# A change to a kernel

A Trainium2 kernel in raw Bass. Each change is traced through the code before it is run; then its result is given, and at the end why.

## The inputs

From the reference program:

~~~python
D_MODEL = 1024
BATCH = 1
SEQ = 512
DEPTH = 1
HEAD_DIM = 64
ATTN_HEADS = 8
ATTN_W = ATTN_HEADS * HEAD_DIM
CONV_W = 256
MEM_HEADS = 4
MEM_W = MEM_HEADS * HEAD_DIM
MIX_W = ATTN_W + CONV_W + MEM_W
N_MEM = 256
DILATED_PATTERNS = ((128, 1), (512, 4), (2048, 16))
ROPE_THETA = 500000.0
ROT_DIM = HEAD_DIM // 4
CONV_K = 31
FFN_CONV_K = 3
D_FF = 2816
IN_COLS = 3 * ATTN_W + 2 * CONV_W + MEM_W
SPLITS = (ATTN_W, 2 * ATTN_W, 3 * ATTN_W, 3 * ATTN_W + 2 * CONV_W)
NORM_EPS = 1e-6
NEG_INF = -1e30
DEPTH_2 = 2
FOX_HEADS = 8
NSA_HEADS = 8
NSA_KV_HEADS = 2
NSA_GROUP = NSA_HEADS // NSA_KV_HEADS
CMP_BLOCK = 32
CMP_STRIDE = 16
CMP_HIDDEN = 4 * HEAD_DIM
SEL_BLOCK = 64
SEL_TOPK = 16
WINDOW = 512
Q_BLOCK = 128
ROPE_DIM = HEAD_DIM // 4
D_FF_2 = 4 * D_MODEL
RMS_EPS = 1e-6
FORGET_BIAS_INIT = 3.0
FORCE_SCORE = 1e6
NEG_BIG = -1e30
FOX_W = FOX_HEADS * HEAD_DIM
NSA_W = NSA_HEADS * HEAD_DIM
KV_W = NSA_KV_HEADS * HEAD_DIM
D_IN = sum(SPLITS_2)
def setup_inputs(seed=0):
    out = dict(first_inputs(seed))
    for name, value in second_inputs(seed + 1).items():
        if name != "x":
            out[name + "_2"] = value
    return out
def setup_inputs(seed=0):
    import zlib
    import numpy as np
    out = dict(_drawn_inputs(seed))
    spreads = {}
    factors = {'mix_norm_g': 6.98,
     'mem_norm_g': 8.0,
     'q_norm_g': 8.0,
     'k_norm_g': 8.0,
     'mq_norm_g': 8.0,
     'mk_norm_g': 8.0,
     'conv_dw_b': 4.167,
     'conv_ln_g': 6.126,
     'conv_ln_b': 7.287,
     'ffn_norm_g': 3.717,
     'ffn_dw_b': 3.722,
     'norm_mix_2': 7.44,
     'b_forget_2': 5.378,
     'cmp_pos_2': 8.0,
     'cmp_b1_2': 8.0,
     'cmp_b2_2': 8.0,
     'norm_mlp_2': 3.831,
     'norm_final_2': 2.867}
    for name, (base, spread) in spreads.items():
        noise = np.random.default_rng([zlib.crc32(name.encode()), seed]).standard_normal(out[name].shape)
        drawn = base * np.exp(spread * noise) if base else spread * noise
        out[name] = __import__('jax').numpy.asarray(drawn.astype(out[name].dtype))
    for name, factor in factors.items():
        out[name] = (out[name] * factor).astype(out[name].dtype)
    return out
~~~

## The kernel

This version passes the check below. Parts that the changes do not touch are left out, as marked.

~~~python
import numpy as np
import concourse.bass as bass
from concourse import mybir
from contextlib import ExitStack
P = 128
S = 512
D = 1024
DC = D // P
HD = 64
NMEM = 256
CONV_K, CONV_W = 31, 256
HALO = CONV_K // 2
FF1, FF2 = 2816, 4096
LAYERS = 2
CMP_LEN, CMP_STEP = 32, 16
NCMP = (S - CMP_LEN) // CMP_STEP + 1
EPS = 1e-6
BIG = 1e30
TT = S // P
RING = 3
# ... lines 21 to 45 left out
def build(nc, xT, memT, positions, wstream, params, fconst, bconst, lncount, trig2, out):
# ... lines 47 to 50 left out
    with ctx:
# ... lines 52 to 55 left out
        def sem(name):
            return ctx.enter_context(nc.semaphore(name))
        w_raw = at("w_raw", [RING, 1024], f32, 0)
        w_hi = at("w_hi", [RING, 1024], f32r, 12 * KIB)
        w_lo = at("w_lo", [RING, 1024], f32r, 24 * KIB)
# ... lines 61 to 64 left out
        T = R + 88 * KIB
# ... lines 66 to 129 left out
        hid_hi = at("hid_hi", [16, S], f32r, R)
        hid_lo = at("hid_lo", [16, S], f32r, R + 32 * KIB)
        sq = at("sq", [2, S], f32, T)
        rt = at("rt", [S], f32, T + 4 * KIB)
        ri = at("ri", [S], f32, T + 6 * KIB)
        tmp = at("tmp", [3, S], f32, T + 8 * KIB)
        t1 = at("t1", [S], f32, T + 14 * KIB)
        acc = t1
# ... lines 138 to 142 left out
        yout = at("yout", [DC, S], f32, 52 * KIB)
        Q = T + 16 * KIB
# ... lines 145 to 148 left out
        bc = at("bc", [5 * P + 4 * 248 + 8 * P], bf16, Q)
# ... lines 150 to 157 left out
        ident, rot, headmean, mean1024, mean256 = (fc[:, i * P:(i + 1) * P] for i in range(5))
# ... lines 159 to 161 left out
        identb, causal = bc[:, 0:P], bc[:, P:5 * P]
        cmask = bc[:, 5 * P:5 * P + 4 * 248].rearrange("p (t n) -> p t n", t=4)
        headsel = bc[:, 5 * P + 4 * 248:].rearrange("p (h n) -> p h n", h=8)
        def pcol(name, i=0, n=1):
            a = PAR[name][0] + i
            return par[:, a:a + n]
        ps = [ctx.enter_context(nc.psum_tensor(f"bank{i}", [P, S], f32)) for i in range(8)]
        w_loaded = [sem(f"w_loaded{i}") for i in range(RING)]
        wake_set, zero_set, w_rounded, w_split, blocks_done = sem("wake_set"), sem("zero_set"), sem("w_rounded"), sem("w_split"), sem("blocks_done")
        x_loaded = [sem(f"x_loaded{n}") for n in range(4)]
        mem_loaded, par_loaded, mask_loaded, pos_loaded, lnc_loaded = (
            sem(n) for n in ("mem_loaded", "par_loaded", "mask_loaded", "pos_loaded", "lnc_loaded"))
        norm_sq, norm_sum, norm_rt, norm_hi, norm_lo = (
            sem(n) for n in ("norm_sq", "norm_sum", "norm_rt", "norm_hi", "norm_lo"))
        par_early, fc_loaded, norm_cols = sem("par_early"), sem("fc_loaded"), sem("norm_cols")
        norm_acc, norm_ri, norm_row = sem("norm_acc"), sem("norm_ri"), sem("norm_row")
        csc_kept, trig_scaled = sem("csc_kept"), sem("trig_scaled")
        rope_split, rot_rounded = sem("rope_split"), sem("rot_rounded")
        rs_kept, rs_applied, rope_in, gated = sem("rs_kept"), sem("rs_applied"), sem("rope_in"), sem("gated")
        act_took, dve_took, dve_chain, act_chain = (
            sem(n) for n in ("act_took", "dve_took", "dve_chain", "act_chain"))
        qk_sq, qk_sum, qk_var, qk_rt, qk_ri, qk_wide, qk_row, qk_raw, qk_final, rope_sum = (
            sem(n) for n in ("qk_sq", "qk_sum", "qk_var", "qk_rt", "qk_ri", "qk_wide", "qk_row", "qk_raw", "qk_final",
                             "rope_sum"))
        rotated, roped, v_turned, v_kept = sem("rotated"), sem("roped"), sem("v_turned"), sem("v_kept")
        trig_angle, trig_filled, trig_packed, trig_ready = (
            sem(n) for n in ("trig_angle", "trig_filled", "trig_packed", "trig_ready"))
        norm_gx, w1_took, w1_kept, w1_folded = sem("norm_gx"), sem("w1_took"), sem("w1_kept"), sem("w1_folded")
        scored, row_min, row_exp, row_sum, p_scaled, p_turned, p_kept, pv_done = (
            sem(n) for n in ("scored", "row_min", "row_exp", "row_sum", "p_scaled", "p_turned", "p_kept",
                             "pv_done"))
        conv_taps, ln_sum, ln_centred, ln_sq, ln_rt, ln_full, ln_hi, ln_lo = (
            sem(n) for n in ("conv_taps", "ln_sum", "ln_centred", "ln_sq", "ln_rt", "ln_full", "ln_hi", "ln_lo"))
        ln_ri, ln_row = sem("ln_ri"), sem("ln_row")
        o_hi, o_lo = sem("o_hi"), sem("o_lo")
        ff_lin, ff_silu, ff_full, ff_sq, ff_hi, ff_lo = (
            sem(n) for n in ("ff_lin", "ff_silu", "ff_full", "ff_sq", "ff_hi", "ff_lo"))
        mix_full, mix_rounded, mix_split = sem("mix_full"), sem("mix_rounded"), sem("mix_split")
        fg_turned, fg_abs, fg_exp, fg_log, fg_cum, fg_parts = (
            sem(n) for n in ("fg_turned", "fg_abs", "fg_exp", "fg_log", "fg_cum", "fg_parts"))
        cmp_full, cmp_out, cmp_biased, cmp_rot, cmp_kept = (
# ... lines 203 to 208 stand in the diff
                 "gg": "act", "add": "dve", "fg": "dve", "fu": "dve", "cp": "dve", "kz": "act",
                 "gate": "act", "qr": "dve", "kr": "dve", "cmp": "act", "w1": "w1", "sig": "dve",
                 "fox": "dve", "nsa": "dve", "relu": "dve"}
        def tile(kind, i, block, n, bank=None):
            who = TAKER[kind]
            taken[who] += 1
            tiles.append((kind, i, block, n, len(tiles) % 4 if bank is None else bank, who, taken[who]))
            return len(tiles) - 1
        IN1 = []
        for n, (kind, i) in enumerate(IN1_ORDER):
            IN1.append(tile(kind, i, B_IN1 + n, 1, n if n < 4 else (n - 4) % 3))
        QK = {t: e for e, t in enumerate(t for t in IN1 if tiles[t][0] in ("q", "k", "qm", "km"))}
        ROPE = {t: n for n, t in enumerate(t for t in IN1 if tiles[t][0] in ("q", "k"))}
        TURNED = {t: n for n, t in enumerate(t for t in IN1 if tiles[t][0] in ("v", "vm"))}
        def tokens(t):
            return NMEM if tiles[t][0] in ("km", "vm") else S
        OUT1 = [tile("add", m, B_OUT1 + m, 1) for m in range(DC)]
        UP1 = [tile(("fg", "fu")[i % 2], i // 2, B_UP1 + i, 1) for i in range(44)]
        DN1 = [tile("add", m, B_DOWN1 + DOWN1_BLOCKS * m, DOWN1_BLOCKS) for m in range(DC)]
# ... lines 228 to 231 left out
        LIN = []
        for l in range(LAYERS):
            o = B_L + l * LAYER_BLOCKS
            ph = {"in": [tile(k, i, o + IN2 + n, 1) for n, (k, i) in enumerate(HEAD2)]}
            for n, four in enumerate(TURN2):
                c = o + TURNS + 6 * n
                ph["in"].append(tile("w1", n, c, 4, 7))
                ph["in"] += [tile(k, i, c + (1, 2, 4, 5)[m], 1) for m, (k, i) in enumerate(four)]
            ph["cmp"] = [t for t in ph["in"] if tiles[t][0] == "w1"]
            ph["gates"] = [tile("sig", n, o + GATES + n, 1, 3) for n in range(16)]
            ph["mix"] = [[tile(k, m, o + BOTH + m, 1, 2 * (m % 3) + n) for n, k in enumerate(("fox", "nsa"))]
                         for m in range(DC)]
            ph["out"] = [tile("add", m, o + OUT2 + m, 1) for m in range(DC)]
            for half in range(2):
                u = o + UPDOWN + 32 * half
                ph[f"up{half}"] = [tile("relu", i, u + i, 1) for i in range(16)]
                ph[f"down{half}"] = [tile("add", m, u + 16 + 2 * m, 2) for m in range(DC)]
            LIN.append(ph)
        def idx_of_rope(t):
            return tiles[t][1] + (4 if tiles[t][0] == "kr" else 0)
        def filled(t):
            return tiles[t][2] + tiles[t][3]
        def took(t):
# ... lines 255 to 260 stand in the diff
            return (DC - 2) * n + max(n - 2, 0)
        NORM_AFTER = {2: OUT1, 3: DN1, 4: LIN[0]["out"], 5: LIN[0]["down1"], 6: LIN[1]["out"], 7: LIN[1]["down1"]}
        SCALED = {}
        for t in IN1[0:4] + UP1 + [t for ph in LIN for t in ph["in"] if tiles[t][0] in ("gate", "kz", "cmp", "v")]:
            SCALED[t] = len(SCALED) + 1
        NORM_G = {0: "mix_g", 1: "mem_g", 2: "ffn_g", 3: "norm_mix0", 4: "norm_mlp0", 5: "norm_mix1",
                  6: "norm_mlp1", 7: "norm_final"}
        U1 = ([("b1", 2 * p + r, t) for p in range(4) for t in range(TT) for r in range(2)]
              + [("mem", 2 * p + r, t) for p in range(2) for t in range(TT) for r in range(2)])
# ... lines 270 to 279 left out
        def width(u):
            kind, _, t = units[u][:3]
# ... lines 282 to 300 left out
        def group_output(u):
            _, h, t = units[u][:3]
# ... lines 303 to 314 left out
        def _(sp):
            sp.dma_start(w_raw[:, 0, :], wstream[0]).then_inc(w_loaded[0], 16)
            for n in range(4):
                sp.dma_start(x[:, 2 * n:2 * n + 2, :], xT[:, 2 * n:2 * n + 2, :]).then_inc(x_loaded[n], 16)
            for s in range(1, RING):
                sp.dma_start(w_raw[:, s, :], wstream[s]).then_inc(w_loaded[s], 16)
            sp.dma_start(mem_x[:, :, :], memT).then_inc(mem_loaded, 16)
            def load(slot, b, unsplit_before=False):
                if unsplit_before:
                    sp.wait_ge(blocks_done, b + (1 - RING))
                else:
                    sp.wait_ge(w_split, b + (1 - RING))
                sp.dma_start(w_raw[:, slot, :], wstream[b]).then_inc(w_loaded[slot], 16)
            for b in range(RING, SINES_AT):
                load(b % RING, b)
            sp.wait_ge(trig_packed, 1)
            sp.wait_ge(trig_filled, 2)
            for n, full in enumerate((sin1, cos1)):
                for row in (0, 8, 64, 72):
                    sp.dma_start(full[row:row + 8, :].rearrange("f (a j) -> f a j", a=16),
                                 trig[:, n, :]).then_inc(trig_ready, 16)
            for n, (b0, b1) in enumerate(RUNS):
                b0 = max(b0, SINES_AT)
                if n:
                    load(b0 % RING, b0, unsplit_before=True)
                    b0 += 1
                with sp.Fori(0, (b1 - b0) // RING) as turn:
                    for j in range(RING):
                        load((b0 + j) % RING, turn * RING + (b0 + j))
                for b in range(b0 + (b1 - b0) // RING * RING, b1):
                    load(b % RING, b)
                if b1 < NBLOCKS:
# ... lines 347 to 352 stand in the diff
                pool.wait_ge(w_loaded[slot], loads * 16)
                if not first:
                    pool.wait_ge(blocks_done, b + (1 - RING))
                nc.gpsimd.tensor_tensor(w_hi[:, slot, :], w_raw[:, slot, :], zeros,
                                        ALU.add).then_inc(w_rounded, 1)
                pool.wait_ge(w_rounded, b + 1)
                nc.gpsimd.tensor_tensor(w_lo[:, slot, :], w_raw[:, slot, :], w_hi[:, slot, :].bitcast(f32),
                                        ALU.subtract).then_inc(w_split, 1)
            nc.gpsimd.memset(zero[:, :], 0.0).then_inc(zero_set, 1)
            nc.gpsimd.memset(cos1[:, :], 1.0).then_inc(trig_filled, 1)
            nc.gpsimd.memset(sin1[:, :], 0.0).then_inc(trig_filled, 1)
            zeros = bass.AP(zero[:, :].tensor, zero[:, :].offset, [zero[:, :].ap[0], [0, 1024]])
            pool.wait_ge(zero_set, 1)
            for s in range(RING):
                split(s, 1, s, first=True)
            def split_run(b0, b1):
                with pool.Fori(0, (b1 - b0) // RING) as turn:
# ... lines 370 to 373 left out
            for n, (b0, b1) in enumerate(RUNS):
                split_run(b0, b1)
                if b1 < NBLOCKS:
                    with pool.Fori(0, 4) as turn:
                        for j in range(6):
                            slot, loads = (b1 + j) % RING, turn * 2 + ((b1 + j) // RING + 1)
                            if j in (0, 3):
                                pool.wait_ge(w_loaded[slot], loads * 16)
                                pool.wait_ge(w_split, turn * 6 + (b1 + j))
                                pool.sem_inc(w_rounded, 1)
                                pool.sem_inc(w_split, 1)
# ... lines 385 to 387 left out
        def _(pe):
            last_on_bank = {}
            def linear(t, hi, lo, cols_, chunks, ready=None, first_chunk=0, last=True, base=0, part=None):
                kind, i, block_, n, bank, _, _ = tiles[t]
                c0, c1 = part or (0, chunks)
                if c0 == 0:
                    if bank in last_on_bank:
                        pe.wait_ge(*took(last_on_bank[bank]))
                    last_on_bank[bank] = t
                for c in range(c0, c1):
                    b_, j = block_ + (c + base) // 8, (c + base) % 8
                    if j == 0 or c == 0:
                        pe.wait_ge(w_split, b_ + 1)
                    if ready is not None:
                        pe.wait_ge(ready[0], ready[1] + c + 1)
                    wh, wl = w_hi[:, b_ % RING, j * P:(j + 1) * P], w_lo[:, b_ % RING, j * P:(j + 1) * P]
                    a_h, a_l = hi[:, first_chunk + c, 0:cols_], lo[:, first_chunk + c, 0:cols_]
                    nc.tensor.matmul(ps[bank][:, 0:cols_], wh, a_h, start=c == 0, stop=False)
                    nc.tensor.matmul(ps[bank][:, 0:cols_], wh, a_l, start=False, stop=False)
# ... lines 407 to 412 stand in the diff
                pe.wait_ge(w_split, b_ + 1)
                for c in range(4 * q, 4 * q + 4):
                    rows, j = slice(64 * (c % 2), 64 * (c % 2) + 64), c % 4
                    mm = nc.tensor.matmul(ps[bank][rows, kv * 256:(kv + 1) * 256], cmp_g[:, kv, c, :],
                                          w_raw[:, b_ % RING, j * 256:(j + 1) * 256], start=c < 2, stop=c >= 14)
                mm.then_inc(blocks_done, 1)
            def fold_w1(l, kv):
                pe.wait_ge(w1_kept, 2 * l + kv + 1)
                for f in range(2):
                    a_ = P + (2 * kv + f) * 2 * NCMP
                    mm = nc.tensor.matmul(ps[4][:, a_:a_ + 2 * NCMP], w1sum[:, f * P:(f + 1) * P], fold,
                                          start=True, stop=True)
                mm.then_inc(w1_folded, 1)
            def norm_rows(n):
                pe.wait_ge(norm_acc, adds_before(n + 1))
                if n == 2:
                    pe.wait_ge(qk_final, len(QK))
                else:
                    pe.wait_ge(norm_rt, n)
                nc.tensor.matmul(ps[7][:, :], mean1024, acc[:, :], start=True, stop=True).then_inc(norm_sum, 1)
            def norm_mean_half(n, part, cols_=S):
                last = (DC - 1) % 2
                if part == 0:
                    pe.wait_ge(norm_acc, adds_before(n) + DC - 2)
                    if n == 1:
                        pe.wait_ge(rs_kept, 1)
                    elif n:
                        pe.wait_ge(norm_rt, n)
                else:
                    pe.wait_ge(norm_sq, DC * (n + 1))
                src = (sq if n != 1 else sqm)[:, last, :] if part else (acc if n != 1 else accm)[:, :]
                for t in range(cols_ // P):
                    mm = nc.tensor.matmul(ps[7][:, t:t + 1], src[:, t * P:(t + 1) * P], mean1024[:, 0:1],
                                          start=part == t == 0, stop=part == 1 and t == cols_ // P - 1)
                return mm
# ... lines 448 to 456 stand in the diff
                    col = ri[:, t:t + 1]
                    mm = nc.tensor.matmul(ps[7][:, t * P:(t + 1) * P], bass.AP(col.tensor, col.offset, [col.ap[0], [0, P]]),
                                          ident, start=True, stop=True)
                mm.then_inc(norm_row, 1)
            def linear_pair(ta, tb, ready, n=None):
                for c in range(DC):
                    linear(ta, hn_hi, hn_lo, S, DC, ready, part=(c, c + 1))
                    linear(tb, hn_hi, hn_lo, S, DC, part=(c, c + 1))
                    if n is not None and c == 3:
                        norm_rows(n)
            def turn_tile(src, bank, n, rows=P):
                for t in range(n):
                    mm = nc.tensor.transpose(ps[bank][:, t * rows:(t + 1) * rows], src[0:rows, t * P:(t + 1) * P],
                                             ident[0:rows, 0:rows])
                return mm
            def rotate(n, src, cols_=S):
# ... lines 473 to 476 left out
                nc.tensor.matmul(ps[5][:, 0:cols_], rot, src, start=True, stop=True).then_inc(rotated, 1)
# ... lines 478 to 481 left out
            def scores(i, u0, freed, n=2):
                kind = units[i][0]
                for u in range(i, i + n):
                    _, h, t = units[u][:3]
# ... lines 486 to 494 left out
                for u in range(i, i + n):
                    _, h, t = units[u][:3]
# ... lines 497 to 507 left out
                    mm = nc.tensor.matmul(s_bank(u)[:, 0:w], q_, k_, start=kind != "fox", stop=True)
                    mm.then_inc(scored, 1)
            def turn(j, u0):
                for u in (j, j + 1):
# ... lines 512 to 514 left out
                    for c in range(width(u) // P):
                        mm = nc.tensor.transpose(ps[4 + u % 2][:, c * P:(c + 1) * P],
                                                 prow[:, u % 4, c * P:(c + 1) * P], ident)
                    mm.then_inc(p_turned, 1)
            def values(j):
                kind, _, t = units[j][:3]
# ... lines 521 to 524 left out
                for c in range(n):
                    for u in (j, j + 1):
# ... lines 527 to 532 left out
                        mm = nc.tensor.matmul(ps[6][rows, 0:P], v_, pT[:, u % 4, c * P:(c + 1) * P],
                                              start=c == 0, stop=c == n - 1)
                mm.then_inc(pv_done, 1)
            def group_values(j):
# ... lines 537 to 542 left out
                for c in range(t2 + 1):
                    for r in range(2):
# ... lines 545 to 550 left out
                        else:
                            mm = nc.tensor.matmul(ps[6][rows, P:2 * P], v_, held[:, 2 + r, c * P:(c + 1) * P],
                                                  start=False, stop=kind == "fox" and c == t2)
                if kind == "win":
                    for r in range(2):
                        mm = nc.tensor.matmul(ps[6][HD * r:HD * r + HD, 0:2 * P], vbd[:, r, (h % 4) * HD:(h % 4 + 1) * HD],
# ... lines 557 to 615 left out
            def conv_mean():
                pe.wait_ge(conv_taps, 2 * CONV_K)
                for c in range(2):
                    mm = nc.tensor.matmul(ps[3][:, :], mean256, conv_acc[:, c, :], start=c == 0, stop=c == 1)
# ... lines 620 to 657 left out
            for i in range(len(IN1) + 2):
# ... lines 659 to 686 left out
                if 0 <= i - 1 < len(IN1):
                    t = IN1[i - 1]
                    w = tokens(t)
                    if t in QK:
# ... lines 691 to 693 left out
                        for c in range(w // P):
                            mm = nc.tensor.matmul(ps[4][:, 2 * c:2 * c + 2], sq[:, QK[t] % 2, c * P:(c + 1) * P],
# ... lines 696 to 731 left out
            for l in range(LAYERS):
# ... lines 733 to 751 left out
                for i in range(len(jobs) + 2):
# ... lines 753 to 788 left out
                    if i == 7:
                        pe.wait_ge(fg_log, l + 1)
                        for t in range(TT):
                            mm = nc.tensor.matmul(ps[4][0:8, t * P:S], lf[:, t, :], tri[:, 0:S - t * P],
                                                  start=t == 0, stop=t == TT - 1)
                        mm.then_inc(fg_cum, 1)
                    if i == 15:
                        pe.wait_ge(*took(ph["cmp"][1]))
                        for g in range(2):
                            for f in range(2):
                                mm = nc.tensor.matmul(ps[4][:, g * NCMP:(g + 1) * NCMP], pcol(f"w2_k{l}", f * P, P),
# ... lines 800 to 806 left out
                    if i == 25:
                        pe.wait_ge(*took(ph["cmp"][3]))
                        pe.wait_ge(v_kept, v_done)
                        for g in range(2):
                            for f in range(2):
                                mm = nc.tensor.matmul(ps[6][0:NCMP, g * HD:(g + 1) * HD],
                                                      hidc[:, 1, f, g * NCMP:(g + 1) * NCMP],
                                                      pcol(f"w2_v{l}", f * HD, HD), start=f == 0, stop=f == 1)
                        mm.then_inc(cmp_out, 1)
# ... lines 816 to 818 left out
                for m in range(DC):
                    fox_, nsa_ = ph["mix"][m]
                    if m >= 2:
                        linear(fox_, ya_hi, ya_lo, S, 4, last=False)
                    if m == 0:
                        pe.wait_ge(o_lo, outputs_before(u1))
                    linear(nsa_, yn_hi, yn_lo, S, 4, base=4)
                first, second = ph["out"][0:2]
                linear(first, mx_hi, mx_lo, S, DC, (mix_split, DC * l), part=(0, 6))
                linear(second, mx_hi, mx_lo, S, DC, part=(0, 2))
                linear(first, mx_hi, mx_lo, S, DC, (mix_split, DC * l), part=(6, DC))
                linear(second, mx_hi, mx_lo, S, DC, part=(2, DC))
                for t in ph["out"][2:]:
                    linear(t, mx_hi, mx_lo, S, DC)
                for half in range(2):
                    up = ph[f"up{half}"]
                    if half == 0:
                        linear_pair(up[0], up[1], (norm_lo, DC * (4 + 2 * l)), 4 + 2 * l)
                    for t in up[2 * (1 - half):]:
# ... lines 838 to 852 stand in the diff
            act.dma_start(par[:, 0:EARLY], params[:, 0:EARLY]).then_inc(par_early, 16)
            act.dma_start(fc[:, :], fconst).then_inc(fc_loaded, 16)
            def norm_first(n, src, hi):
                for c in range(DC):
                    if n == 0 and c % 2 == 0:
                        act.wait_ge(x_loaded[c // 2], 16)
                    if n == 0 and c == 0:
                        act.wait_ge(par_early, 16)
                    A(hi[:, c, :], src[:, c, :], ACT.Identity, scale=pcol(NORM_G[n], c)).then_inc(norm_hi, 1)
                    if n == 0 and c % 2 == 1:
                        if c > 1:
                            act.wait_ge(norm_lo, c - 1)
                        A(ps[5][:, :], src[:, c, :], ACT.Identity, scale=pcol(NORM_G[n], c)).then_inc(norm_gx, 1)
            def norm_first_squares(n, src):
                for c in range(DC):
                    if n == 0 and c >= 3:
                        act.wait_ge(norm_acc, c - 2)
                    elif n and c >= 2:
                        act.wait_ge(norm_acc, (DC - 2) * n + max(c - 2, 1))
                    A(first_sq(c) if n == 0 else mem_sq(c), src[:, c, :], ACT.Square).then_inc(norm_sq, 1)
            def norm_first_root(n, cols_=S):
                act.wait_ge(norm_sum, n + 1)
                A(rt[:, 0:cols_ // P], ps[7][:, 0:cols_ // P], ACT.Sqrt, bias=pcol("eps")).then_inc(norm_rt, 1)
            def norm(n, src):
                for c in range(DC):
                    act.wait_ge(dve_took, tiles[NORM_AFTER[n][c]][6])
                    if c >= 2:
                        act.wait_ge(norm_acc, adds_before(n) + max(c - 2, 1))
                    else:
                        act.wait_ge(norm_sum, n)
# ... lines 883 to 888 stand in the diff
                    A(hn_hi[:, c, :], x[:, c, :], ACT.Identity, scale=pcol(NORM_G[n], c)).then_inc(norm_hi, 1)
                    if c >= 2:
                        act.wait_ge(norm_acc, adds_before(n) + max(c - 2, 1))
                    else:
                        act.wait_ge(norm_sum, n)
                    A(sq[:, c % 2, :], x[:, c, :], ACT.Square).then_inc(norm_sq, 1)
                act.wait_ge(norm_sum, n + 1)
                A(rt[:, :], ps[7][:, :], ACT.Sqrt, bias=pcol("eps")).then_inc(norm_rt, 1)
            def exp_row(u):
                kind, w = units[u][0], width(u)
                act.wait_ge(row_min, u + 1)
                src = srow[:, u % 4, :] if kind == "b1" else s_bank(u)[:, 0:w]
                k = col_of(u)
                ins = A(exponentials(u), src, ACT.Exp, scale=-1.0, bias=cols[:, 0, k:k + 1], accum_out=cols[:, 1, k:k + 1])
                if kind not in GATED:
                    ins.then_inc(row_exp, 1)
                else:
                    ins.then_inc(row_sum, 1)
                    act.wait_ge(row_sum, sum(1 for v in units[:u + 1] if v[0] in GATED))
                    _, h, t = units[u][:3]
# ... lines 909 to 973 left out
            for i in range(len(IN1) + 1):
# ... lines 975 to 990 left out
                if i < len(IN1):
                    t = IN1[i]
                    kind, idx, _, _, bank = tiles[t][:5]
# ... lines 994 to 1022 left out
                if 1 <= i:
# ... lines 1024 to 1026 left out
                    if t in QK:
                        e, n8 = QK[t], 2 * w // P
                        q_like = kind in ("q", "qm")
                        half = slice(8 * (e % 2), 8 * (e % 2) + n8)
# ... lines 1031 to 1037 left out
                        col = cols[:, 1, half]
# ... lines 1039 to 1058 left out
            for j in range(22 + 1):
                for k in range(2):
                    if j < 22:
# ... lines 1062 to 1066 left out
                        A(yrow[:, (2 * j + k) % 4, :], ps[tiles[t][4]][:, :], ACT.Identity, scale=pcol("ffn_w", 3 * ch + 1),
                          bias=pcol("ffn_b", ch)).then_inc(ff_lin, 1)
# ... lines 1069 to 1076 left out
            for l in range(LAYERS):
# ... lines 1078 to 1081 left out
                for i in range(len(jobs) + 1):
                    if i < len(jobs):
                        t = jobs[i]
                        kind, idx, _, _, bank = tiles[t][:5]
# ... lines 1086 to 1089 left out
                        src = ps[bank]
# ... lines 1091 to 1118 left out
                    if i >= 2 and tiles[jobs[i - 2]][0] == "w1" and tiles[jobs[i - 2]][1] % 2:
# ... lines 1120 to 1124 left out
                        for f in range(2):
                            a_ = P + (2 * kv + f) * 2 * NCMP
                            A(hidc[:, kv, f, :], ps[4][:, a_:a_ + 2 * NCMP], ACT.Gelu_apprx_tanh,
                              bias=pcol(f"b1_{'kv'[kv]}{l}", f)).then_inc(w1_took, 1)
# ... lines 1129 to 1137 left out
                norm_ahead(4 + 2 * l, ph["out"])
                for half in range(2):
                    for i, t in enumerate(ph[f"up{half}"]):
                        n = 22 + 32 * l + 16 * half + i
                        act.wait_ge(*took(t))
                        act.wait_ge(ff_lo, n - 1)
                        if half and i == 0:
                            act.wait_ge(blocks_done, filled(ph["down0"][-1]))
# ... lines 1146 to 1156 stand in the diff
            chain = [0]
            def link(ins):
                chain[0] += 1
                ins.then_inc(dve_chain, 1)
                dve.wait_ge(dve_chain, chain[0])
            def norm_add(n, c, cols_=S):
                dve.wait_ge(norm_sq, DC * n + c + 1)
                if c > 1:
                    dve.wait_ge(norm_acc, adds_before(n) + c - 1)
                run, q_ = (accm, sqm) if n == 1 else (acc, sq)
                V.tensor_tensor(run[:, 0:cols_], q_[:, 0, 0:cols_] if c == 1 else run[:, 0:cols_],
                                first_sq(c) if n == 0 else mem_sq(c) if n == 1 else q_[:, c % 2, 0:cols_],
                                ALU.add).then_inc(norm_acc, 1)
            def norm_inverse(n, cols_=S):
                dve.wait_ge(norm_rt, n + 1)
                V.reciprocal(ri[:, 0:cols_ // P], rt[:, 0:cols_ // P]).then_inc(norm_ri, 1)
            def norm_factor(n):
                dve.wait_ge(norm_rt, n + 1)
                V.reciprocal(rs[:, :], rt[:, :]).then_inc(rs_kept, 1)
            def scale(t):
# ... lines 1177 to 1188 stand in the diff
                    V.scalar_tensor_tensor(out=lo[:, c, :], in0=src[:, c, :], scalar=pcol(NORM_G[n], c),
                                           in1=hi[:, c, :].bitcast(f32), op0=ALU.mult, op1=ALU.subtract).then_inc(norm_lo, 1)
            def norm_columns(n, cols_=S):
                a, b = (0, TT) if n == 0 else (TT, TT + cols_ // P)
                dve.wait_ge(norm_rt, n + 1)
                V.tensor_scalar(cols[:, 3, a:b], ps[7][:, 0:b - a], EPS, EPS, ALU.add, ALU.mult)
                V.reciprocal(cols[:, 2, a:b], rt[:, 0:b - a]).then_inc(norm_cols, 1)
            taps = [0]
            def conv_tap():
# ... lines 1198 to 1202 left out
                src, w = conv_in[:, c, k:k + S], pcol("conv_w", c * CONV_K + k)
                run = ps[3][:, :]
                if k == 0:
                    dve.wait_ge(*took(IN1[2 * c]))
# ... lines 1207 to 1263 left out
            def write_output(j, hi, lo, n):
                dve.wait_ge(pv_done, outputs_before(j) + 1)
                src = ps[6][:, 0:n]
                if len(hi.shape) == 3:
                    src = src.rearrange("p (h n) -> p h n", n=P)
# ... lines 1269 to 1281 left out
            def attend(u0, un, gate_tiles):
# ... lines 1283 to 1296 left out
                for g in range(1, 17):
# ... lines 1298 to 1302 left out
                    dve.wait_ge(blocks_done, filled(gate_tiles[g - 1]))
                    V.tensor_tensor(sg[:, g - 1, :], ps[3][:, :], rs[:, :], ALU.mult).then_inc(dve_took, 1)
                    if g < 16:
                        minima(j + 4)
                        minima(j + 6)
                    if g == 1 or units[j - 4][0] == "win":
                        write_output(j - 4, *group_output(j - 4), 2 * P)
                    if g < 16:
                        scale_rows(j + 4)
# ... lines 1312 to 1318 stand in the diff
                        norm_add(n, m - 1)
                    if n is not None and n < 7:
                        dve.wait_ge(norm_hi, DC * n + m + 1)
# ... lines 1322 to 1328 stand in the diff
            for c in range(DC):
                gx = ps[4 + c % 2][:, :]
                if c % 2 == 0:
                    dve.wait_ge(x_loaded[c // 2], 16)
                if c >= 2:
                    dve.wait_ge(norm_lo, c - 1)
                if c % 2 == 0:
                    link(V.tensor_scalar(gx, x[:, c, :], pcol("mix_g", c), None, ALU.mult))
                    dve.wait_ge(norm_hi, c + 1)
# ... lines 1338 to 1369 left out
            for i in range(len(IN1) + 2):
# ... lines 1371 to 1396 left out
                if 0 <= i - 1 < len(IN1) and IN1[i - 1] in QK:
                    t = IN1[i - 1]
                    kind, idx, _, _, bank = tiles[t][:5]
                    if t in ROPE:
                        n = ROPE[t]
                        part = (t1, ri)[n % 2]
# ... lines 1403 to 1410 left out
                    half = slice(8 * (e % 2), 8 * (e % 2) + n8)
# ... lines 1412 to 1427 left out
                if 0 <= i - 2 < len(IN1) and IN1[i - 2] in QK:
# ... lines 1429 to 1432 left out
                    if t in ROPE:
                        n = ROPE[t]
                        part = (t1, ri)[n % 2]
# ... lines 1436 to 1456 left out
            for j in range(22 + 1):
                for k in range(2):
# ... lines 1459 to 1471 left out
                    if j < 22:
                        t = UP1[2 * j + k]
                        ch, y, src = j + 22 * k, yrow[:, (2 * j + k) % 4, :], ps[tiles[t][4]]
# ... lines 1475 to 1481 left out
            for l in range(LAYERS):
# ... lines 1483 to 1495 left out
                for i in range(len(jobs) + 2):
                    if 0 <= i - 2 < len(jobs) and tiles[jobs[i - 2]][0] in ("qr", "kr"):
                        t = jobs[i - 2]
                        kind, idx, _, _, bank = tiles[t][:5]
# ... lines 1500 to 1512 left out
                    if i < len(jobs) and tiles[jobs[i]][0] in ("qr", "kr"):
                        kind, idx, _, _, bank = tiles[jobs[i]][:5]
# ... lines 1515 to 1540 left out
                    if i < len(jobs) and tiles[jobs[i]][0] == "cmp":
                        kv = tiles[jobs[i]][1]
                        dve.wait_ge(*took(jobs[i]))
                        for g in range(2):
                            src = cmp_t[:, g, 0:1]
                            src = bass.AP(src.tensor, src.offset, [src.ap[0], [2, 16], [CMP_STEP, NCMP]])
# ... lines 1547 to 1587 left out
                    if i == 19:
                        dve.wait_ge(cmp_rot, l + 1)
                        for g in range(2):
                            cs_ = [csc[:, n, 0:NCMP] for n in range(2)]
# ... lines 1592 to 1600 left out
                for m in range(DC):
# ... lines 1602 to 1605 left out
                    V.scalar_tensor_tensor(out=mt[:, 0, :], in0=sg[:, 2 * m, :], scalar=1.0, in1=ps[tiles[fox_][4]][:, :],
                                           op0=ALU.add, op1=ALU.mult).then_inc(dve_took, 1)
                    V.scalar_tensor_tensor(out=mt[:, 1, :], in0=sg[:, 2 * m + 1, :], scalar=1.0, in1=ps[tiles[nsa_][4]][:, :],
                                           op0=ALU.add, op1=ALU.mult).then_inc(dve_took, 1)
                    dve.wait_ge(*took(nsa_))
                    V.tensor_tensor(tmp[:, m % 3, :], mt[:, 0, :], mt[:, 1, :], ALU.add).then_inc(mix_full, 1)
# ... lines 1612 to 1618 left out
                for half in range(2):
                    up = ph[f"up{half}"]
                    for i in range(len(up) + 1):
                        n = 22 + 32 * l + 16 * half + i
                        if i < len(up):
                            dve.wait_ge(blocks_done, filled(up[i]))
                            if n >= 25:
                                dve.wait_ge(ff_sq, n - 24)
                            V.scalar_tensor_tensor(out=tmp[:, n % 3, :], in0=ps[tiles[up[i]][4]][:, :], scalar=0.0,
                                                   in1=rs[:, :], op0=ALU.max, op1=ALU.mult).then_inc(dve_took, 1)
                        if i:
                            dve.wait_ge(ff_hi, n)
# ... lines 1631 to 1637 stand in the diff
    w = w.reshape(kc_, P, mt_, P).transpose(2, 1, 0, 3)
    pad = -kc_ % 8
    if pad:
        w = np.concatenate([w, np.zeros((mt_, P, pad, P), w.dtype)], axis=2)
    return w.reshape(mt_, P, (kc_ + pad) // 8, 1024).transpose(0, 2, 1, 3).reshape(-1, P, 1024)
def _stream(i):
    w, kvm = i["w_in"][0], i["w_mem_kv"][0]
    glu = w[:, 1536:2048].reshape(D, 2, 2, P).transpose(0, 2, 1, 3).reshape(D, 512)
    at = {"ga": (glu, 0, 256), "gg": (glu, 128, 256), "q": (w, 0, P), "k": (w, 512, P), "v": (w, 1024, P),
# ... lines 1647 to 1673 left out
        for half in range(2):
# ... lines 1675 to 1733 left out
    both = ((p[:, None] % 64 == n[None, :]) & (n[None, :] < 2 * NCMP)).astype(f)
# ... lines 1735 to 1742 left out
        for part in (0, 32, 64):
# ... lines 1744 to 1774 left out
~~~

## The check

Each version is built for the chip and then run in the instruction-level simulator with its race detector on. The run must end, and the outputs must be finite and agree with the reference within bounds. A version can fail by a data race, a semaphore race, a deadlock, NaN or inf, wrong values, a read of memory that it has not written, or a refusal by the build. The simulator fills memory that was never written with NaN and refuses most reads of bytes that still belong to an earlier tile.

## Change 1, to the kernel above

~~~diff
--- before.py
+++ after.py
@@ -203,6 +203,8 @@
             sem(n) for n in ("cmp_full", "cmp_out", "cmp_biased", "cmp_rot", "cmp_kept"))
         c_scored, c_shift, c_exp, c_prob, c_turned, c_kept = (
             sem(n) for n in ("c_scored", "c_shift", "c_exp", "c_prob", "c_turned", "c_kept"))
+        end_full, end_added, end_sq, end_sum, end_rt, end_ri, end_row = (
+            sem(n) for n in ("end_full", "end_added", "end_sq", "end_sum", "end_rt", "end_ri", "end_row"))
         trig2_loaded, out_full, out_stored = sem("trig2_loaded"), sem("out_full"), sem("out_stored")
         tiles, taken = [], {"act": 0, "dve": 0, "w1": 0}
         TAKER = {"q": "dve", "k": "dve", "qm": "act", "km": "act", "v": "act", "vm": "act", "ga": "dve",
@@ -255,6 +257,10 @@
             return {"act": act_took, "dve": dve_took, "w1": w1_took}[tiles[t][5]], tiles[t][6]
         def first_sq(c):
             return sq[:, 0, :] if c == 0 else sq[:, 1, :] if c == DC - 1 else ps[6 + c % 2][:, :]
+        def end_half(half):
+            return slice(half * (S // 2), (half + 1) * (S // 2))
+        def end_bank(half):
+            return ps[(7, 4)[half]]
         def mem_sq(c):
             return sqm[:, c % 2, :] if c in (0, DC - 1) else ps[(6, 4)[c % 2]][:, 0:NMEM]
         def adds_before(n):
@@ -347,6 +353,11 @@
                     with sp.Fori(0, 4) as turn:
                         for j in range(6):
                             load((b1 + j) % RING, turn * 6 + (b1 + j), unsplit_before=j in (0, 3))
+            for half in range(2):
+                for c in range(0, DC, half + 1):
+                    sp.wait_ge(out_full, DC * half + c + 1)
+                    sp.dma_start(out[:, c, end_half(half)], yout[:, c, end_half(half)]).then_inc(out_stored, 16)
+            sp.wait_ge(out_stored, 16 * 2 * DC)
         @block.gpsimd
         def _(pool):
             def split(slot, loads, b, first=False):
@@ -407,6 +418,41 @@
                     mm = nc.tensor.matmul(ps[bank][:, 0:cols_], wl, a_h, start=False, stop=c == chunks - 1)
                     if last and (j == 7 or c == chunks - 1):
                         mm.then_inc(blocks_done, 1)
+            def linear_end(t, hi, lo, half, c0, c1):
+                _, _, block_, _, bank, _, _ = tiles[t]
+                if half == c0 == 0:
+                    pe.wait_ge(*took(last_on_bank[bank]))
+                cs_, sums = end_half(half), ps[(bank, 0)[half]]
+                for c in range(c0, c1):
+                    b_, j = block_ + c // 8, c % 8
+                    if half == 0 and j == 0:
+                        pe.wait_ge(w_split, b_ + 1)
+                    wh, wl = w_hi[:, b_ % RING, j * P:(j + 1) * P], w_lo[:, b_ % RING, j * P:(j + 1) * P]
+                    nc.tensor.matmul(sums[:, cs_], wh, hi[:, c, cs_], start=c == 0, stop=False)
+                    nc.tensor.matmul(sums[:, cs_], wh, lo[:, c, cs_], start=False, stop=False)
+                    mm = nc.tensor.matmul(sums[:, cs_], wl, hi[:, c, cs_], start=False, stop=c == 15)
+                if c1 == 16:
+                    mm.then_inc(end_full, 1)
+            def end_sums():
+                pe.wait_ge(norm_acc, adds_before(7) + DC - 2)
+                pe.wait_ge(norm_rt, 7)
+                for t in range(TT):
+                    nc.tensor.matmul(end_bank(t // 2)[:, t:t + 1], acc[:, t * P:(t + 1) * P], mean1024[:, 0:1],
+                                     start=t % 2 == 0, stop=False)
+            def end_mean(half):
+                pe.wait_ge(end_sq, half + 1)
+                for t in (2 * half, 2 * half + 1):
+                    mm = nc.tensor.matmul(end_bank(half)[:, t:t + 1], sq[:, (DC - 1) % 2, t * P:(t + 1) * P],
+                                          mean1024[:, 0:1], start=False, stop=t % 2 == 1)
+                mm.then_inc(end_sum, 1)
+            def end_spread(half):
+                pe.wait_ge(end_ri, half + 1)
+                for t in (2 * half, 2 * half + 1):
+                    col = ri[:, t:t + 1]
+                    mm = nc.tensor.matmul(ps[5 + half][:, t * P:(t + 1) * P],
+                                          bass.AP(col.tensor, col.offset, [col.ap[0], [0, P]]),
+                                          ident, start=True, stop=True)
+                mm.then_inc(end_row, 1)
             def linear_w1(t, half):
                 _, n, block_, _, bank, _, _ = tiles[t]
                 kv, b_, q = n // 2, block_ + 3 * half, 2 * (n % 2) + half
@@ -448,9 +494,9 @@
             def norm_mean(n, cols_=S):
                 norm_mean_half(n, 0, cols_)
                 norm_mean_half(n, 1, cols_).then_inc(norm_sum, 1)
-            def stay_awake(n):
+            def stay_awake(n, bank=6):
                 for _ in range(n):
-                    nc.tensor.matmul(ps[6][:, :], identb, bc[:, 5 * P:9 * P], start=True, stop=True)
+                    nc.tensor.matmul(ps[bank][:, :], identb, bc[:, 5 * P:9 * P], start=True, stop=True)
             def norm_spread(n, cols_=S):
                 pe.wait_ge(norm_ri, 2 if n else 1)
                 for t in range(cols_ // P):
@@ -838,15 +884,20 @@
                         linear(t, hn_hi, hn_lo, S, DC)
                     for n, t in enumerate(ph[f"down{half}"]):
                         if t == LIN[-1]["down1"][-1]:
-                            linear(t, hid_hi, hid_lo, S, 16, part=(0, 12))
-                            norm_mean_half(7, 0)
-                            linear(t, hid_hi, hid_lo, S, 16, part=(12, 16))
+                            linear_end(t, hid_hi, hid_lo, 0, 0, 12)
+                            end_sums()
+                            linear_end(t, hid_hi, hid_lo, 0, 12, 16)
+                            linear_end(t, hid_hi, hid_lo, 1, 0, 5)
+                            end_mean(0)
+                            linear_end(t, hid_hi, hid_lo, 1, 5, 9)
+                            end_spread(0)
+                            linear_end(t, hid_hi, hid_lo, 1, 9, 16)
                         else:
                             linear(t, hid_hi, hid_lo, S, 16, (ff_lo, 22 + 32 * l + 16 * half) if n == 0 else None)
-            stay_awake(5)
-            norm_mean_half(7, 1).then_inc(norm_sum, 1)
-            stay_awake(2)
-            norm_spread(7)
+            stay_awake(3, 1)
+            end_mean(1)
+            stay_awake(2, 1)
+            end_spread(1)
         @block.scalar
         def _(act):
             A = nc.scalar.activation
@@ -883,6 +934,22 @@
                     A(sq[:, c % 2, :], src[:, c, :], ACT.Square).then_inc(norm_sq, 1)
                 act.wait_ge(norm_sum, n + 1)
                 A(rt[:, 0:TT], ps[7][:, 0:TT], ACT.Sqrt, bias=pcol("eps")).then_inc(norm_rt, 1)
+            def norm_end():
+                for c in range(DC - 1):
+                    act.wait_ge(dve_took, tiles[NORM_AFTER[7][c]][6])
+                    if c >= 2:
+                        act.wait_ge(norm_acc, adds_before(7) + max(c - 2, 1))
+                    else:
+                        act.wait_ge(norm_sum, 7)
+                    A(sq[:, c % 2, :], x[:, c, :], ACT.Square).then_inc(norm_sq, 1)
+                c = DC - 1
+                act.wait_ge(norm_acc, adds_before(7) + c - 2)
+                for half in range(2):
+                    cs_, ts_ = end_half(half), slice(2 * half, 2 * half + 2)
+                    act.wait_ge(end_added, half + 1)
+                    A(sq[:, c % 2, cs_], x[:, c, cs_], ACT.Square).then_inc(end_sq, 1)
+                    act.wait_ge(end_sum, half + 1)
+                    A(rt[:, ts_], end_bank(half)[:, ts_], ACT.Sqrt, bias=pcol("eps")).then_inc(end_rt, 1)
             def norm_ahead(n, ts_):
                 for c in range(DC):
                     act.wait_ge(dve_took, tiles[ts_[c]][6])
@@ -1146,11 +1213,11 @@
                         A(sq[:, n % 2, :], tmp[:, n % 3, :], ACT.Square).then_inc(ff_sq, 1)
                         act.wait_ge(ff_sq, n - 21)
                         A(hid_hi[:, i, :], sq[:, n % 2, :], ACT.Copy).then_inc(ff_hi, 1)
-            norm(7, x)
-            for c in range(DC):
-                act.wait_ge(out_full, c + 1)
-                act.dma_start(out[:, c, :], yout[:, c, :]).then_inc(out_stored, 16)
-            act.wait_ge(out_stored, 16 * DC)
+            norm_end()
+            for c in range(1, DC, 2):
+                act.wait_ge(out_full, DC + c + 1)
+                act.dma_start(out[:, c, end_half(1)], yout[:, c, end_half(1)]).then_inc(out_stored, 16)
+            act.wait_ge(out_stored, 16 * 2 * DC)
         @block.vector
         def _(dve):
             V = nc.vector
@@ -1177,12 +1244,21 @@
                 dve.wait_ge(blocks_done, filled(t))
                 bank = ps[tiles[t][4]]
                 V.tensor_tensor(bank[:, :], bank[:, :], rs[:, :], ALU.mult).then_inc(rs_applied, 1)
-            def norm(n, src):
-                norm_inverse(n)
-                dve.wait_ge(norm_row, 2)
+            def end_add(t, half):
+                cs_ = end_half(half)
+                dve.wait_ge(end_full, half + 1)
+                V.tensor_tensor(x[:, DC - 1, cs_], ps[(tiles[t][4], 0)[half]][:, cs_], x[:, DC - 1, cs_],
+                                ALU.add).then_inc(end_added, 1)
+            def end_scale(half):
+                cs_, ts_ = end_half(half), slice(2 * half, 2 * half + 2)
+                dve.wait_ge(end_rt, half + 1)
+                V.reciprocal(ri[:, ts_], rt[:, ts_]).then_inc(end_ri, 1)
+                dve.wait_ge(end_row, half + 1)
                 for c in range(DC):
-                    V.scalar_tensor_tensor(out=yout[:, c, :], in0=src[:, c, :], scalar=pcol(NORM_G[n], c), in1=ps[7][:, :],
-                                           op0=ALU.mult, op1=ALU.mult).then_inc(out_full, 1)
+                    if c == DC - 1:
+                        dve.wait_ge(end_added, half + 1)
+                    V.scalar_tensor_tensor(out=yout[:, c, cs_], in0=x[:, c, cs_], scalar=pcol(NORM_G[7], c),
+                                           in1=ps[5 + half][:, cs_], op0=ALU.mult, op1=ALU.mult).then_inc(out_full, 1)
             def norm_low(n, src, hi, lo, chunks):
                 for c in chunks:
                     dve.wait_ge(norm_hi, DC * n + c + 1)
@@ -1312,7 +1388,7 @@
                         scale_rows(j + 6)
                 write_output(j, *group_output(j), 2 * P)
             def add_residual(ts_, n=None):
-                for m, t in enumerate(ts_):
+                for m, t in enumerate(ts_[:-1] if n == 7 else ts_):
                     dve.wait_ge(blocks_done, filled(t))
                     V.tensor_tensor(x[:, m, :], ps[tiles[t][4]][:, :], x[:, m, :], ALU.add).then_inc(dve_took, 1)
                     if n is not None and 2 <= m < DC - 1:
@@ -1322,7 +1398,7 @@
                         V.scalar_tensor_tensor(out=hn_lo[:, m, :], in0=x[:, m, :], scalar=pcol(NORM_G[n], m),
                                                in1=hn_hi[:, m, :].bitcast(f32), op0=ALU.mult,
                                                op1=ALU.subtract).then_inc(norm_lo, 1)
-                    if n is not None and m >= DC - 2 and (n < 7 or m < DC - 1):
+                    if n is not None and m >= DC - 2:
                         norm_add(n, m)
             V.memset(wake[:, :], 0.0).then_inc(wake_set, 1)
             dve.wait_ge(par_early, 16)
@@ -1631,7 +1707,9 @@
                             V.tensor_tensor(hid_lo[:, i - 1, :], sq[:, (n - 1) % 2, :], hid_hi[:, i - 1, :].bitcast(f32),
                                             ALU.subtract).then_inc(ff_lo, 1)
                     add_residual(ph[f"down{half}"], 5 + 2 * l if half else None)
-            norm(7, x)
+            for half in range(2):
+                end_add(LIN[-1]["down1"][-1], half)
+                end_scale(half)
 def _blocks(w, chunks=8):
     k, m = w.shape
     kc_, mt_ = k // P, m // P
~~~

### Trace

1. Hunks in order.
- Seven semaphores `end_*` are added.
- `end_half` gives columns 0-255 or 256-511, and `end_bank` gives `ps[7]` or `ps[4]`.
- SP gains 12 stores of `yout` halves and a wait on `out_stored`.
- PE gains `linear_end`, `end_sums`, `end_mean` and `end_spread`. They use the tile's own bank and banks 0, 7, 4, 5 and 6.
- `stay_awake` takes a bank, and the tail uses bank 1.
- The last `down1` tile is now computed in two column halves.
- ACT gains `norm_end` (`sq`, `rt`) and keeps 4 stores.
- DVE gains `end_add` and `end_scale` (`x`, `ri`, `yout`).
- `add_residual` skips the last tile when n is 7.

2. Which bank does the last tile have, and does it collide with bank 0? `tile` uses `len(tiles) % 4`. IN1 holds 22 entries if its kinds follow the widths (q4, k4, v4, qm2, km2, vm2, ga2, gg2). OUT1, UP1 and DN1 add 8+44+8, giving 82. Each layer adds x "in" tiles, then 16+16+8+16+8+16+8 = 88. `down1[7]` of layer 1 therefore has index 82+2x+88+80+7, which is odd for any x. Its bank is 1 or 3, never 0. Lines 228 to 231 are left out, so the count assumes that they add no tile. With bank 3 the two halves use banks 3 and 0. With bank 1 they use 1 and 0.

3. Is bank 0 free when half 1 starts there with no `took` wait? PE has already passed `end_sums`, which waits `norm_acc >= adds_before(7) + 6`. The sixth add is `norm_add(7, 6)`, which follows `dve_took` of `down1[6]` on the in-order DVE queue. Every earlier tile has been read out by then, in bank 0 or any other. Half 0 has its own wait: `half == c0 == 0` is true for the first call and waits on the last user of its bank. That user is `down1[3]`, since `linear` updated `last_on_bank`.

4. Does the add count still reach 6? For n = 7 the loop runs m = 0..6. At m = 2..6, `norm_add(n, m - 1)` makes adds 1..5, and at m = 6 the last condition makes add 6. For n < 7 the condition is true at m = 6 and 7 as before. Add 6 waits `norm_sq >= 63`, and `norm_end` increments it for c = 0..6, from 56 to 63. This closes.

5. Weights: half 0 waits `w_split` at c = 0 and c = 8, covering both blocks. Half 1 rereads the same slots without a wait. Can Pool overwrite them? They are the last two blocks of the stream, so nothing later is loaded into them. `linear_end` never increments `blocks_done`; who needs it? The last split waits `blocks_done >= NBLOCKS - 3`, and the tiles before this one bring it to NBLOCKS - 2. The old DVE wait `filled(t)` for this tile is gone with the shortened loop. No stall comes from the missing two increments.

6. Accumulation: half 0 runs c = 0..11, then `end_sums` in banks 7 and 4, then c = 12..15. The Trainium skill says that `first_mm` clears bits over one bank only, so the interleaving is harmless. In bank 7, t = 0 has start and clears all bits, and t = 1 overwrites column 1 on clear bits. In bank 4, t = 2 starts and t = 3 overwrites. `end_mean` adds without start to the same columns, so each column holds the mean over chunks 0..6 plus chunk 7. Half 1 in bank 0 starts at c = 0 and stops at c = 15. `end_full` is incremented only when `c1 == 16`, once per half.

7. Were banks 7, 4, 5 and 6 released by their readers? Bank 7: `pe.wait_ge(norm_rt, 7)` covers the root of norm 6. Bank 4 is new here. Its earlier readers in layer 1 belong to attention and compression, on ACT and DVE. The add waited on in step 3 comes after those on DVE, and it waited on a square by ACT, so both queues are past them. The same wait covers bank 5 and the `write_output` reads of bank 6.

8. Deadlock test, walking the chain.
- PE gives `end_full` 1, and DVE gives `end_added` 1.
- ACT squares half 0 (`end_sq` 1), and PE's `end_mean(0)` gives `end_sum` 1.
- ACT gives `end_rt` 1, DVE gives `end_ri` 1, and PE's `end_spread(0)` gives `end_row` 1.
- DVE writes eight halves of `yout`. PE meanwhile issues c = 9..15 and gives `end_full` 2.
- The second round is the same, with thresholds of 2.

No engine waits for something behind its own wait. `norm_end` waits `norm_sum >= 7`, which norms 0..6 supply; the dropped eighth increment has no printed waiter.

9. Concurrent PSUM use: while DVE reads half 0 from bank 3 (or 1), PE writes bank 0. While ACT reads bank 7, PE writes bank 0. While DVE reads bank 5, PE writes 0 and 1. While DVE reads bank 0 in `end_add(1)`, PE is at `stay_awake(3, 1)` in bank 1. If the tile's bank is 1, `end_add(0)` has finished reading it, since PE waited `end_sq` 1. ACT reads bank 4 after `end_sum` 2, when PE goes to bank 1. No pair meets.

10. SBUF hazards: `sq[:, 1]` is overwritten at c = 7 after `norm_acc` reaches +5, and add 5 is its last reader. Half 1 of that row is disjoint from what `end_mean(0)` reads. `acc` is not written after add 6. `rt[:, 0:2]` overwrites bytes that `norm_factor(6)` read; ACT waits `end_added`, a later DVE instruction. `ri` columns 0:2 and 2:4 are disjoint. The Trainium skill warns that a DVE read after a DVE write needs a semaphore. The scaling of `x` chunk 7 has `dve.wait_ge(end_added, half + 1)`. Chunks 0..6 are covered through ACT's `dve_took` waits, then `end_sq`, `end_sum`, `end_rt` and `end_row`.

11. `yout` half 0 is now written while PE still reads `hid_hi` and `hid_lo` for half 1. Do they overlap? `yout` spans 52 to 68 KiB. `hid_hi` spans R to R+32 KiB and `hid_lo` R+32 to R+64; T is R+88. The value of R stands in lines 61 to 64, left out. The rings end at 36 KiB. `x` (16 KiB) and the two `hn` buffers (32 KiB) are live beside `hid`, and the 24 KiB between `hid_lo` and T cannot hold both `hn`. A layout of 36 + 48 = 84 KiB for R fits this, with `yout` on an `hn` buffer whose last reader was `up1`. The printed lines show no overlap, but do not prove its absence.

12. Values: `end_spread` with `ident` and a broadcast `ri` column puts token n's factor in column n on every partition. Columns t*P line up with `cs_`. The gain is `NORM_G[7]`, as before.

13. Stores: SP issues c = 0..7 for half 0 and c = 0, 2, 4, 6 for half 1, and ACT issues c = 1, 3, 5, 7 for half 1. That makes 16 disjoint stores, 256 increments, and both waits are for `16 * 2 * DC` = 256. Two queues share `out_stored`, but only the full total is waited on, so no partial count can be mistaken. `out_full` comes from DVE alone in order, with thresholds 1..8 and then 9..16.

14. Operands: each instruction has one PSUM input at most, fp32, within one bank. The semaphore names stay below the 256 on the core, of which some are reserved.

15. Weighing: every wait is met, bank and buffer reuse is ordered, and the counts agree. The riskiest new access is half 1's write to bank 0 without its own `took` wait, closed by `pe.wait_ge(norm_acc, adds_before(7) + DC - 2)`. The residue is the unseen R against `yout`. The forecast is a pass.

Verdict before the run: it passes the check (chance of passing: 89 in 100).

### Result

The version passed the check. It also gave the right result on a Trainium2 chip.

## Why change 1 passed

A near version failed with a data race:

~~~text
PsumBankConflict: PSUM bank conflict (core 0): DVE READ(bank3) and the earlier PE WRITE(bank3) both use PSUM bank 3, partitions 0-31, and nothing orders them: the earlier instruction is PE instruction #9910 and engine DVE is only synchronized with PE instructions through #9895.
Prior Instruction I-12514 :  PE Matmult out=[dt.float32@bank3_set+256:[[512, 128], [1, 256]]] in=[dt.float32r@hid_hi_118_set+2304:[[8192, 128], [1, 256]], dt.float32r@w_lo_51_set+2560:[[3072, 128], [1, 128]]] start_tensor_calc=False stop_tensor_calc=False tile_size=(128, 128) tile_position=(0, 0) 
[cut]
~~~

From that version to this one:

~~~diff
--- before.py
+++ after.py
@@ -423,5 +423,5 @@
                 if half == c0 == 0:
                     pe.wait_ge(*took(last_on_bank[bank]))
-                cs_ = end_half(half)
+                cs_, sums = end_half(half), ps[(bank, 0)[half]]
                 for c in range(c0, c1):
                     b_, j = block_ + c // 8, c % 8
@@ -429,7 +429,7 @@
                         pe.wait_ge(w_split, b_ + 1)
                     wh, wl = w_hi[:, b_ % RING, j * P:(j + 1) * P], w_lo[:, b_ % RING, j * P:(j + 1) * P]
-                    nc.tensor.matmul(ps[bank][:, cs_], wh, hi[:, c, cs_], start=c == 0, stop=False)
-                    nc.tensor.matmul(ps[bank][:, cs_], wh, lo[:, c, cs_], start=False, stop=False)
-                    mm = nc.tensor.matmul(ps[bank][:, cs_], wl, hi[:, c, cs_], start=False, stop=c == 15)
+                    nc.tensor.matmul(sums[:, cs_], wh, hi[:, c, cs_], start=c == 0, stop=False)
+                    nc.tensor.matmul(sums[:, cs_], wh, lo[:, c, cs_], start=False, stop=False)
+                    mm = nc.tensor.matmul(sums[:, cs_], wl, hi[:, c, cs_], start=False, stop=c == 15)
                 if c1 == 16:
                     mm.then_inc(end_full, 1)
@@ -895,7 +895,7 @@
                         else:
                             linear(t, hid_hi, hid_lo, S, 16, (ff_lo, 22 + 32 * l + 16 * half) if n == 0 else None)
-            stay_awake(3, 0)
+            stay_awake(3, 1)
             end_mean(1)
-            stay_awake(2, 0)
+            stay_awake(2, 1)
             end_spread(1)
         @block.scalar
@@ -1248,5 +1248,6 @@
                 cs_ = end_half(half)
                 dve.wait_ge(end_full, half + 1)
-                V.tensor_tensor(x[:, DC - 1, cs_], ps[tiles[t][4]][:, cs_], x[:, DC - 1, cs_], ALU.add).then_inc(end_added, 1)
+                V.tensor_tensor(x[:, DC - 1, cs_], ps[(tiles[t][4], 0)[half]][:, cs_], x[:, DC - 1, cs_],
+                                ALU.add).then_inc(end_added, 1)
             def end_scale(half):
                 cs_, ts_ = end_half(half), slice(2 * half, 2 * half + 2)
~~~

The place most likely to break is the last `down1` tile, now computed in two column halves. DVE reads half 0 as soon as `end_full` reaches 1, while PE goes straight on with half 1. The Trainium skill's PSUM page decides it: two engines on one bank and quadrant at once collide even at disjoint columns.

`cs_, sums = end_half(half), ps[(bank, 0)[half]]` sends half 1 to bank 0, and `end_add` reads `ps[(tiles[t][4], 0)[half]]`. The near version kept both halves in `ps[bank]`. Its message shows this pair: a DVE READ of bank3 against a PE matmult at `bank3_set+256`, 256 columns wide, with `w_lo` at +2560. That is half 1 at slot 2, j = 4, and DVE is synchronized only through #9895 while the write is #9910. The reader is likely `end_add(…, 0)`.

Bank 0 needs no `took` wait of its own: `pe.wait_ge(norm_acc, adds_before(7) + DC - 2)` in `end_sums` comes after the DVE read of `down1[6]`, and half 1 is issued later. `stay_awake(3, 1)` moves from bank 0 to bank 1, because bank 0 is what `end_add` reads for half 1.

The trace in hindsight. The forecast was right. Steps 2, 3 and 9 decided it: separate banks for the halves, and bank 0 released by the sixth add. The message settles the tile's bank as 3, so step 9's branch for bank 1 is not needed.

The pass bears out step 8's "No engine waits for something behind its own wait". Step 7 is false where it says that bank 4's earlier readers in layer 1 "belong to attention and compression": `2 * (m % 3) + n` puts the mix tiles of m = 2 and 5 in banks 4 and 5, and DVE reads them after the attention. Its conclusion stands, since those DVE reads come before the sixth add.

Step 2 assumed that left-out lines add no tile, and took IN1's 22 entries from widths. Step 7 also rested on left-out attention lines for the other readers of banks 4 to 6. Step 11 guessed R; the simulator's pass settles that no unordered overlap of `yout` with `hid` was met. The chip run gave the right result too.

To carry over. When a tile's output is split so that one engine reads the first half while PE computes the second, check that the halves lie in different PSUM banks, since disjoint columns of one bank and quadrant still collide, and find the wait that frees the second bank.
